# Two-layer backbone with gated recurrent mixer, softmax attention mixer and feed-forward blocks

A Trainium2 kernel in Tile, and a series of changes to it. Each change is traced through the code, then its result is given.

The kernel keeps five 128-token tiles of the residual stream `x` in SBUF and runs mixers and feed-forward blocks over them, with layer norms between. Products with the split weights are formed by `mm3` from a high and a low float32r part, three matmuls into one PSUM bank, and `fold` adds the gated bank to `x`. In `mixer_ab`, `intra` forms the attention inside chunks, `chain` carries a state over 64-token chunks in each direction, `inter` adds the state terms to the same `o` bank, and `finish` normalises that bank into the `ots` blocks that `out_proj` multiplies. TensorE does the matmuls and transposes, while VectorE and ScalarE evacuate PSUM and, with GpSimd, combine. Tile pools with fixed slot counts per tag, and the semaphores that Tile derives from reads and writes, order the work, with some `tc.issue_after` edges.

## The inputs

The reference program's inputs, by name, type and shape:

~~~text
x_prompt: float32 [1, 128, 1024]
x_sample: float32 [1, 512, 1024]
state_hgrn: float32 [1, 1, 2, 4, 128, 128]
state_gla: float32 [1, 1, 2, 4, 64, 128]
cache_k: float32 [1, 1, 128, 4, 64]
cache_v: float32 [1, 1, 128, 4, 64]
c: float32 [1, 1024]
c_ctx: float32 [1024]
w_mod: float32 [2, 1024, 9216]
b_mod: float32 [2, 9216]
ln_g: float32 [2, 3, 1024]
ln_b: float32 [2, 3, 1024]
ffn_w1: float32 [2, 2, 1024, 2816]
ffn_w3: float32 [2, 2, 1024, 2816]
ffn_w2: float32 [2, 2, 2816, 1024]
w_in_ab: float32 [1, 1024, 4128]
hgrn_lb: float32 [2, 2, 512]
gla_gate_up: float32 [1, 2, 16, 256]
gla_gate_b: float32 [1, 2, 256]
norm_a: float32 [1, 128]
norm_b: float32 [1, 128]
w_out_ab: float32 [1, 1024, 1024]
w_qkv_c: float32 [1, 1024, 1536]
sink_c: float32 [1, 16]
w_out_c: float32 [1, 1024, 1024]
~~~

## The kernel

This version passes the check below. Parts that the changes do not touch are left out, as marked.

~~~python
import math
from contextlib import ExitStack, nullcontext
import numpy as np
import concourse.bass as bass
import concourse.tile as tile
from concourse import mybir
from concourse._compat import with_exitstack
F32 = mybir.dt.float32
F32R = mybir.dt.float32r
BF16 = mybir.dt.bfloat16
U8 = mybir.dt.uint8
AF = mybir.ActivationFunctionType
ALU = mybir.AluOpType
AX = mybir.AxisListType
P = 128
D = 1024
KT = D // P
NTT = 5
NTOK = NTT * P
FF = 2816
FT = FF // P
ALPHA = 4.0 ** 0.25
LN_EPS = 1e-5
RMS_EPS = 1e-6
DOWN = {1: (0, 1), 3: (2,), 4: (3, 4), 6: (5, 6), 8: (7, 8), 10: (9, 10)}
DOWN_DIRECT = {4: (0, 1, 2, 3), 9: (4, 5, 6, 7, 8), 10: (9, 10)}
PLAIN = 2
HALF = NTOK // 2
NCH = NTOK // 64
@with_exitstack
def tile_backbone(ctx, tc, A):
    nc = tc.nc
    PS = bass.MemoryType.PSUM
    const = ctx.enter_context(tc.tile_pool(name="const", bufs=1))
    xp = ctx.enter_context(tc.tile_pool(name="xp", bufs=1))
    hp = ctx.enter_context(tc.tile_pool(name="hp", bufs=1))
    gp = ctx.enter_context(tc.tile_pool(name="gp", bufs=1))
    lnp = ctx.enter_context(tc.tile_pool(name="lnp", bufs=2))
    rawp = ctx.enter_context(tc.tile_pool(name="rawp", bufs=2))
    wp = ctx.enter_context(tc.tile_pool(name="wp", bufs=4))
    sm = ctx.enter_context(tc.tile_pool(name="sm", bufs=4))
    pst = ctx.enter_context(tc.tile_pool(name="pst", bufs=2, space=PS))
    def cload(name, shape, src, dt=F32):
        t = const.tile(shape, dt, name=name)
        nc.gpsimd.dma_start(t, src)
        return t
    self32 = lnp.tile([4, 2, P], F32, tag="hf", name="self32")
    nc.sync.dma_start(self32, A["sel"])
    ident = cload("ident", [P, P], A["ident"])
    x = [xp.tile([P, D], F32, name=f"x{t}") for t in range(NTT)]
    sel = const.tile([4, 2, P], F32R, name="sel")
    nc.scalar.copy(sel, self32)
    mhalf = const.tile([P, 8], F32, name="mhalf")
# ... lines 54 to 56 left out
    modc = [const.tile([P, 2, 72], F32, name=f"modc{l}") for l in range(2)]
    state = {}
    def after_pow(on=True):
        return tc.issue_after(state["pow"]) if on and "pow" in state else nullcontext()
    def pow_mhalf(dst, src, n):
        state["pow"] = nc.gpsimd.tensor_tensor(dst, src, mhalf[:, 0:n], op=ALU.pow).ins
    def split(raw, dst):
        nc.scalar.copy(dst[:, 0], raw)
        nc.vector.tensor_tensor(dst[:, 1], raw, dst[:, 0].bitcast(F32), op=ALU.subtract)
    def wunit(src, pool=None):
        raw = rawp.tile([P, D], F32, tag="raw", name="raw")
        nc.sync.dma_start(raw, src)
        w = (pool or wp).tile([P, 2, D], F32R, tag="w", name="w")
        split(raw, w)
        return w
    def mm3(out, lhi, llo, rhi, rlo, start, stop, **kw):
        nc.tensor.matmul(out, lhi, rhi, start=start, stop=False, **kw)
        nc.tensor.matmul(out, lhi, rlo, start=False, stop=False, **kw)
        nc.tensor.matmul(out, llo, rhi, start=False, stop=stop, **kw)
    hcur = {}
    def new_h():
        hcur["h"] = hp.tile([P, 2, KT, NTOK], F32R, tag="h", name="h")
    def mod_dot(l, ch, raw, cb, mp, vs=(0, 1)):
        for v in vs:
            j = mp.tile([P, D], BF16, tag="junk", name="junk")
            nc.vector.scalar_tensor_tensor(j, raw, 1.0, cb[v], op0=ALU.mult, op1=ALU.mult,
                                           accum_out=modc[l][:, v, ch:ch + 1])
    def mod_chunk(l, ch, cb, mp):
        raw = lnp.tile([P, D], F32, tag="hf", name="mraw")
        with after_pow():
            nc.sync.dma_start(raw, A["wmod"][l, ch])
        mod_dot(l, ch, raw, cb, mp)
    def mod_part_done(l, part):
        sl = slice(part * 8, part * 8 + 8)
        for v in range(2):
            nc.vector.tensor_tensor(modc[l][:, v, sl], modc[l][:, v, sl], bmod[:, l, sl], op=ALU.add)
    def gate_tile(l, part, half, pool=None):
        g = gp.tile([P, 2, D], F32, tag="gate", name="gate")
        gs = sm.tile([P, 8, 2, 2], F32R, tag="gs", name="gs", bufs=1)
        for v in range(2):
            col = modc[l][:, v, part * 8:part * 8 + 8]
            nc.scalar.copy(gs[:, :, v, 0], col)
            nc.vector.tensor_tensor(gs[:, :, v, 1], col, gs[:, :, v, 0].bitcast(F32), op=ALU.subtract)
        for q in range(2):
            if pool is None:
                row = lnp.tile([4, 512], F32R, tag="hf", name="grow")
            else:
                row = pool.tile([4, 512], F32R, tag="junk", name="grow")
            pt = pst.tile([4, 512], F32, tag="t", name="gpt")
            for i in range(4):
                nc.tensor.transpose(pt[:, i * P:(i + 1) * P],
                                    gs[:, q * 4 + i].rearrange("p a b -> p (a b)").bitcast(F32), ident)
            nc.scalar.copy(row, pt)
            for v in range(2):
                ps = pst.tile([P, 512], F32, tag="t", name="gps")
                nc.tensor.matmul(ps, sel[:, v], row, start=True, stop=True)
                nc.scalar.activation(g[:, v, q * 512:(q + 1) * 512], ps, AF.Copy, scale=0.5 if half else 1.0)
        return g
    abc = [const.tile([P, 2, 2, KT], F32, name=f"abc{i}") for i in range(2)]
    def affine_cols(i, l, part_shift, part_scale, ln):
        ab = abc[i]
        for v in range(2):
            s = modc[l][:, v, part_scale * 8:part_scale * 8 + 8]
            sh = modc[l][:, v, part_shift * 8:part_shift * 8 + 8]
            gcol, bcol = lncol[:, 0, ln], lncol[:, 1, ln]
            nc.vector.scalar_tensor_tensor(ab[:, v, 0], s, 1.0, gcol, op0=ALU.add, op1=ALU.mult)
            nc.vector.scalar_tensor_tensor(ab[:, v, 1], s, 1.0, bcol, op0=ALU.add, op1=ALU.mult)
            nc.vector.tensor_tensor(ab[:, v, 1], ab[:, v, 1], sh, op=ALU.add)
        return ab
    def to_hidden(t, src, ab, quarters=(0, 1)):
# ... lines 127 to 129 left out
        hf = lnp.tile([P, KT, P], F32, tag="hf", name="hf")
        for q in quarters:
            ps = pst.tile([P, 4, P], F32, tag="t", name="trps")
# ... lines 133 to 135 left out
            for i in range(4):
                k = q * 4 + i
                nc.scalar.activation(hf[:, k], ps[:, i], AF.Identity,
                                     bias=ab[:, v, 1, k:k + 1], scale=ab[:, v, 0, k:k + 1])
            qs = slice(q * 4, q * 4 + 4)
            hi = h[:, 0, qs, sl]
            if q == 0 and len(quarters) == 2:
                nc.scalar.copy(hi, hf[:, qs])
            else:
                nc.vector.tensor_copy(hi, hf[:, qs])
            nc.vector.tensor_tensor(h[:, 1, qs, sl], hf[:, qs], hi.bitcast(F32), op=ALU.subtract)
    def ln_rows(ln, pool, tag, bufs):
        rows = []
        for i in range(2):
            t = pool.tile([P, D], F32, tag=tag, name="lnbc", bufs=bufs)
# ... lines 151 to 154 left out
    def half_stats(t, dh):
        if t not in stats:
            stats[t] = sm.tile([P, 2, 6], F32, tag=f"bst{t}", name=f"bst{t}", bufs=1)
        nc.vector.bn_stats(stats[t][:, dh], x[t][:, dh * 512:(dh + 1) * 512])
    def layer_norm(t, ab, rows=None, out=None, hidden=True):
        xt = x[t]
        mv = sm.tile([P, 2], F32, tag="mv", name="mv")
        ve = sm.tile([P, 1], F32, tag="ve", name="ve")
        if t in stats:
            nc.vector.bn_aggr(mv, stats.pop(t))
            nc.vector.tensor_scalar(ve, mv[:, 1:2], LN_EPS, None, op0=ALU.add)
        else:
            nm = sm.tile([P, 1], F32, tag="nmr", name="nmr")
            j = rows[2].tile([P, D], BF16, tag="junk", name="junk")
            nc.scalar.activation(j, xt, AF.Copy, accum_out=mv[:, 0:1])
            nc.vector.tensor_scalar(nm, mv[:, 0:1], -1.0 / D, None, op0=ALU.mult)
            nc.vector.tensor_scalar(mv[:, 0:1], mv[:, 0:1], 1.0 / D, None, op0=ALU.mult)
            j = rows[2].tile([P, D], BF16, tag="junk", name="junk")
            nc.scalar.activation(j, xt, AF.Square, bias=nm, accum_out=mv[:, 1:2])
            nc.vector.tensor_scalar(ve, mv[:, 1:2], 1.0 / D, LN_EPS, op0=ALU.mult, op1=ALU.add)
        rs = sm.tile([P, 1], F32, tag="rs", name="rs")
        pow_mhalf(rs, ve, 1)
        if out is None:
            nm = sm.tile([P, 1], F32, tag="nmr", name="nmr")
            nc.vector.tensor_scalar(nm, mv[:, 0:1], rs, -1.0, op0=ALU.mult, op1=ALU.mult)
            for h in range(2):
                sl = slice(h * 512, h * 512 + 512)
                nc.scalar.activation(xt[:, sl], xt[:, sl], AF.Identity, bias=nm, scale=rs)
            if hidden:
                to_hidden(t, xt, ab)
            return
        for h in range(2):
            sl = slice(h * 512, h * 512 + 512)
            nc.vector.scalar_tensor_tensor(xt[:, sl], xt[:, sl], mv[:, 0:1], rows[0][:, sl],
                                           op0=ALU.subtract, op1=ALU.mult)
        for h in range(2):
            sl = slice(h * 512, h * 512 + 512)
            if t < 4:
                nc.scalar.activation(xt[:, sl], xt[:, sl], AF.Copy, scale=rs)
                nc.gpsimd.tensor_tensor(xt[:, sl], xt[:, sl], rows[1][:, sl], op=ALU.add)
            else:
                nc.vector.scalar_tensor_tensor(xt[:, sl], xt[:, sl], rs, rows[1][:, sl], op0=ALU.mult, op1=ALU.add)
            nc.sync.dma_start(out[:, sl], xt[:, sl])
    def ln_affine(ln):
        rows = {}
        def one(i, t):
            if i not in rows:
                rows[i] = lnp.tile([P, D], F32, tag="hf", name="lnbc")
                nc.sync.dma_start(rows[i], A["lnrow"][ln, i].unsqueeze(0).to_broadcast([P, D]))
            for h in range(2):
                sl = slice(h * 512, h * 512 + 512)
                nc.vector.tensor_tensor(x[t][:, sl], x[t][:, sl], rows[i][:, sl], op=(ALU.mult, ALU.add)[i])
        return [lambda i=i, t=t: one(i, t) for i in range(2) for t in range(NTT)]
    def fold(t, dh, ps, gate, first, last, eng=None):
        sl = slice(dh * 512, dh * 512 + 512)
        v = 1 if t == 4 else 0
        tmp = sm.tile([P, 512], F32, tag="ftmp", name="ftmp", bufs=2)
        state["dve"] = nc.vector.tensor_tensor(tmp, ps, gate[:, v, sl], op=ALU.mult).ins
        if first:
            nc.vector.scalar_tensor_tensor(x[t][:, sl], x[t][:, sl], ALPHA, tmp, op0=ALU.mult, op1=ALU.add)
        else:
            (eng or nc.vector).tensor_tensor(x[t][:, sl], x[t][:, sl], tmp, op=ALU.add)
        if last:
            half_stats(t, dh)
    def start(cp, gq, psu, raws, product):
        early = {(0, 4): 0, (1, 1): 1, (1, 2): 2}
        crow = lnp.tile([4, D], F32, tag="hf", name="crow")
        nc.sync.dma_start(crow, A["crow"])
        cc = sm.tile([P, KT, 2], F32, tag="cc", name="cc", bufs=1)
        nc.scalar.dma_start(cc, A["ccol"])
        flat = [wp.tile([P, 2, D], F32R, tag="w", name="wst").rearrange("p a b -> p (a b)") for _ in range(4)]
        flat += [gq.tile([P, 2 * 2 * NTOK], F32R, tag="g", name="gst")[:, :2 * D] for _ in range(4)]
# ... lines 227 to 241 left out
        for v in range(2):
            t = cp.tile([P, D], F32, tag="cb", name="cb", bufs=2)
            for q in range(2):
                ps = psu.tile([P, 512], F32, tag="u", name="cbps")
# ... lines 246 to 251 left out
        for q in range(2):
            ps = psu.tile([P, 512], F32, tag="u", name="mps")
# ... lines 254 to 259 left out
            row = lnp.tile([2, 512], F32, tag="hf", name="mrow")
            nc.scalar.copy(row, ps[0:2])
            pt = pst.tile([P, 4, 2], F32, tag="t", name="mpt")
# ... lines 263 to 276 left out
    lbr = const.tile([P, 2, 2, 4], F32, name="lbr")
    nc.gpsimd.dma_start(lbr, A["hgrn_lb"])
    lb = const.tile([P, 2, 2, 4], F32, name="lb")
    mx = sm.tile([P, 2, 4], F32, tag="lbm", name="lbm")
# ... lines 281 to 288 left out
    def ffn_direct(li, gate_spec, fillers, nxt, ln):
        with ExitStack() as c2:
            rawp2 = c2.enter_context(tc.tile_pool(name="rawp2", bufs=2))
            gq = c2.enter_context(tc.tile_pool(name="gq", bufs=6))
            et = c2.enter_context(tc.tile_pool(name="et", bufs=2))
            cp = c2.enter_context(tc.tile_pool(name="cp", bufs=1))
            psu = c2.enter_context(tc.tile_pool(name="psu", bufs=6, space=PS))
            cb = []
            for v in range(2 if li > 0 else 0):
                t = cp.tile([P, D], F32, tag="cb", name="cb", bufs=2)
# ... lines 299 to 304 left out
            def rawtile(src):
                count["raw"] += 1
                t = (rawp if count["raw"] % 4 in (1, 2) else rawp2).tile([P, D], F32, tag="raw", name="raw")
                nc.sync.dma_start(t, src)
                return t
            def first_raws(j):
                for i in range(2):
                    first[i, j] = rawtile(A["w13"][li, 0, i, j])
            def wsplit(raw, home=None):
                if home is None:
                    w = wp.tile([P, 2, D], F32R, tag="w", name="w")
                else:
                    w = home.tile([P, 2, 2, NTOK], F32R, tag="g", name="gw").rearrange("p a b c -> p (a b c)")
# ... lines 318 to 320 left out
            NP = FT // 2
# ... lines 322 to 330 left out
            def up(p, gt):
                ws, banks = {}, {}
                h = hcur["h"]
                def unit(i, j):
                    if (i, j) not in ws:
                        ws[i, j] = wsplit(first[i, j] if (p, li) == (0, 0) else rawtile(A["w13"][li, p, i, j]))
                    return ws[i, j]
                def part(g, i, j):
                    w = unit(i, j)
                    for m in range(2):
                        if j == 0:
                            banks[g, i, m] = psu.tile([P, 512], F32, tag="u", name="aps")
                        for k in range(4):
                            o = m * 512 + k * P
                            r = h[:, :, 4 * j + k, g * HALF:(g + 1) * HALF]
                            mm3(banks[g, i, m][:, :HALF], w[:, 0, o:o + P], w[:, 1, o:o + P], r[:, 0], r[:, 1],
                                j + k == 0, j == 1 and k == 3)
# ... lines 348 to 366 left out
                for n, (g, i) in enumerate(order):
                    for j in range(1 if n < early else 0, 2):
                        part(g, i, j)
                    v = et.tile([P, HALF], F32, tag="s", name="s")
# ... lines 371 to 383 left out
            def down(pairs, gs):
                n = len(pairs)
                for dh in range(2):
                    banks = [psu.tile([P, 512], F32, tag="u", name="bps") for _ in range(NTT)]
# ... lines 388 to 396 left out
            def down_last(pairs, gs):
# ... lines 398 to 404 left out
                for t in range(NTT):
                    for dh in range(2):
                        bank = psu.tile([P, 512], F32, tag="u", name="bps")
# ... lines 408 to 414 left out
            def product(n):
                if n == 0:
                    gts[0] = gq.tile([P, 2, 2, NTOK], F32R, tag="g", name="g")
# ... lines 418 to 421 left out
            for p in range(NP):
                if p not in gts:
                    gts[p] = gq.tile([P, 2, 2, NTOK], F32R, tag="g", name="g")
# ... lines 425 to 435 left out
    def ffn_last(li, gate_spec, ln, outs):
        with ExitStack() as c2:
            rawp2 = c2.enter_context(tc.tile_pool(name="rawp2", bufs=2))
            tq = c2.enter_context(tc.tile_pool(name="tq", bufs=1))
            gq = c2.enter_context(tc.tile_pool(name="gq", bufs=2))
            et = c2.enter_context(tc.tile_pool(name="et", bufs=1))
            cp = c2.enter_context(tc.tile_pool(name="cp", bufs=1))
            psu = c2.enter_context(tc.tile_pool(name="psu", bufs=6, space=PS))
            count = {"raw": 0}
            def rawtile(src):
                count["raw"] += 1
                t = (rawp if count["raw"] % 4 in (1, 2) else rawp2).tile([P, D], F32, tag="raw", name="raw")
# ... lines 448 to 450 left out
            tt = tq.tile([P, 6 * 4 * HALF], F32R, tag="t", name="tt").rearrange("p (j a k n) -> p j a k n", j=3, a=2, k=4)
            R = {"B11": h[:, :, 0:4, 0:HALF], "B21": h[:, :, 4:8, 0:HALF], "B22": h[:, :, 4:8, HALF:],
                 "T1": h[:, :, 0:4, HALF:], "T2": tt[:, 0], "T3": tt[:, 1], "T4": tt[:, 2]}
            def wsplit(raw):
                w = wp.tile([P, 2, D], F32R, tag="w", name="w")
                split(raw, w)
                return w
            def temp(tag="m"):
                return et.tile([P, HALF], F32, tag=tag, name=tag, bufs=4 if tag == "m" else 2)
# ... lines 460 to 487 left out
            def plain(p, gt, extra):
# ... lines 489 to 493 left out
                def part(g, i, j):
                    w = ws[i, j]
                    for m in range(2):
                        if j == 0:
                            banks[g, i, m] = psu.tile([P, 512], F32, tag="u", name="aps")
                        for k in range(4):
                            o = m * 512 + k * P
                            r = h[:, :, 4 * j + k, g * HALF:(g + 1) * HALF]
                            mm3(banks[g, i, m][:, :HALF], w[:, 0, o:o + P], w[:, 1, o:o + P], r[:, 0], r[:, 1],
                                j + k == 0, j == 1 and k == 3)
# ... lines 504 to 514 left out
            def pair(p, gt, lead):
# ... lines 516 to 518 left out
                X, Y, Z = {}, {}, {}
                def comb(dst, a, b, op):
                    (nc.vector if lead else nc.gpsimd).tensor_tensor(dst, a, b, op=op)
                def prods(banks, w, name, start):
                    for m in range(2):
                        if start:
                            banks[m] = psu.tile([P, 512], F32, tag="u", name="aps")
                        r = R[name]
                        for k in range(4):
                            o = m * 512 + k * P
                            mm3(banks[m][:, :HALF], w[:, 0, o:o + P], w[:, 1, o:o + P], r[:, 0, k], r[:, 1, k],
                                start and k == 0, k == 3, skip_group_check=True)
                def add(dst, a, b, op=ALU.add):
                    nc.vector.tensor_tensor(dst, a, b, op=op)
                def hidden(a, b, i, j):
# ... lines 534 to 545 left out
                def m6_done():
                    for m in range(2):
                        add(u2[m], Y[m][:, :HALF], m1[m])
                def summed(v, banks, i, j):
                    for m in range(2):
                        add(v[m], v[m], banks[m][:, :HALF])
# ... lines 552 to 591 left out
            NP = FT // 2
            def down(pairs, gs):
# ... lines 594 to 600 left out
                def part(t, dh, s):
                    if s == 0:
                        banks[t, dh] = psu.tile([P, 512], F32, tag="u", name="bps")
                    w, g = us[dh][s], gs[s]
                    for i in range(2):
                        o = i * 512
                        mm3(banks[t, dh], g[:, 0, i, t * P:(t + 1) * P], g[:, 1, i, t * P:(t + 1) * P],
                            w[:, 0, o:o + 512], w[:, 1, o:o + 512], s + i == 0, s == n - 1 and i == 1)
# ... lines 609 to 612 left out
                early = 0 if n == 1 else 2 if last else 4
                for t, dh in order[:early]:
                    part(t, dh, 0)
                for i, (t, dh) in enumerate(order):
                    for s in range(1 if i < early else 0, n):
                        part(t, dh, s)
                    pool = dh == 0 if last else n > 1 or i % 2 == 0
                    fold(t, dh, banks[t, dh], gates[0], pairs[0] == 0, last and t == 4, nc.gpsimd if pool else None)
                    if last and dh == 1:
                        layer_norm(t, None, rows, outs[t])
            gts = {}
            gates = []
            for p in range(NP):
                gts[p] = gt = gq.tile([P, 2, 2, NTOK], F32R, tag="g", name="g")
# ... lines 627 to 638 left out
    def mods(l, parts):
        fl = []
        for p in parts:
            for ch in range(8):
# ... lines 643 to 646 left out
                fl.append(f)
        return fl
    def out_proj(src, ots, gate, first, psp, tag, last=False, ab=None, home=None):
        us = {kt: wunit(src[kt], home if i < 2 else None) for i, kt in enumerate(ots)}
        for t in range(NTT):
            sl = slice(t * P, (t + 1) * P)
            for dh in range(2):
                ps = psp.tile([P, 512], F32, tag=tag, name="ops")
                for i, (kt, (hi, lo)) in enumerate(ots.items()):
                    mm3(ps, hi[:, sl], lo[:, sl], us[kt][:, 0, dh * 512:dh * 512 + 512],
                        us[kt][:, 1, dh * 512:dh * 512 + 512], i == 0, i == len(ots) - 1)
                fold(t, dh, ps, gate, first, last)
            if last:
                layer_norm(t, ab)
    def proj_fm(w, psp, tag, evac, groups=(0, 1)):
        h = hcur["h"]
        for g in groups:
            sl = slice(g * HALF, (g + 1) * HALF)
            ps = psp.tile([P, 512], F32, tag=tag, name="pps")
            for k in range(KT):
                mm3(ps[:, :HALF], w[:, 0, k * P:(k + 1) * P], w[:, 1, k * P:(k + 1) * P],
                    h[:, 0, k, sl], h[:, 1, k, sl], k == 0, k == KT - 1)
            evac(ps[:, :HALF], g * HALF, HALF)
    def proj_tm(ws, psp, tag, evac, tiles=range(NTT)):
        h = hcur["h"]
        for t in tiles:
            ps = psp.tile([P, 512], F32, tag=tag, name="pps")
            for k in range(KT):
                w = ws[k // 4]
                o = (k % 4) * 256
                mm3(ps[:, :256], h[:, 0, k, t * P:(t + 1) * P], h[:, 1, k, t * P:(t + 1) * P],
                    w[:, 0, o:o + 256], w[:, 1, o:o + 256], k == 0, k == KT - 1)
            evac(ps[:, :256], t)
    def mixer_ab(nxt, ln):
        with ExitStack() as c2:
            c1 = c2.enter_context(tc.tile_pool(name="mc1", bufs=1))
            tp = c2.enter_context(tc.tile_pool(name="mtp", bufs=1))
            vsp = c2.enter_context(tc.tile_pool(name="vsp", bufs=1))
            c3 = c2.enter_context(ExitStack())
            ep = c3.enter_context(tc.tile_pool(name="mep", bufs=1))
            psp = c2.enter_context(tc.tile_pool(name="psp", bufs=2, space=PS))
            psc = c2.enter_context(tc.tile_pool(name="psc", bufs=2, space=PS))
            pso = c2.enter_context(tc.tile_pool(name="pso", bufs=2, space=PS))
            masks, ats = [], []
            rsm = c1.tile([P, NTOK + 64], BF16, name="rsm")
            nrm = c1.tile([P, 2], F32, name="nrm")
            gub = c1.tile([P, 2, 2], F32, name="gub")
# ... lines 694 to 696 left out
            def setup_tiles():
                nc.gpsimd.memset(rsm, 1.0)
                nc.gpsimd.memset(rsm.rearrange("p (c t) -> p c t", t=64)[:, :, 0:1], 0.0)
                for d in range(2):
                    m = c1.tile([P, 512], U8, name=f"mk{d}")
                    mf = lnp.tile([P, 512], F32, tag="hf", name="mf")
# ... lines 703 to 705 left out
                for d in range(2):
                    a = c1.tile([P, 512], F32, name=f"ats{d}")
# ... lines 708 to 711 left out
            def scan_unit(q, k, la, d, scale):
# ... lines 713 to 720 left out
                qd = tp.tile([P, NTOK], F32, tag="qd", name="qd", bufs=4)
                nc.scalar.activation(qd, la, AF.Exp, scale=scale)
                nc.vector.tensor_tensor(qd, qd, q, op=ALU.mult)
                ki = ep.tile([P, NTOK], F32, tag="ki", name="ki", bufs=2)
                nc.scalar.activation(ki, la, AF.Exp, scale=-scale)
                nc.vector.tensor_tensor(ki, ki, k, op=ALU.mult)
                eb = tp.tile([P, NCH], F32, tag="eb", name="eb", bufs=4)
                nc.scalar.activation(eb, bv[:, :, last], AF.Exp, scale=scale)
                ku = ep.tile([P, NTOK], F32, tag="ku", name="ku", bufs=1)
# ... lines 730 to 733 left out
                kt = ep.tile([P, NTT, P], F32, tag="kt", name="kt", bufs=3)
                for q4, n in ((0, 4), (4, 1)):
                    ps = pst.tile([P, 4, P], F32, tag="t", name="kps")
                    for i in range(n):
                        t = q4 + i
                        nc.tensor.transpose(ps[:, i], ku[:, t * P:(t + 1) * P], ident)
                    nc.scalar.copy(kt[:, q4:q4 + n], ps[:, :n])
                return qd, ki, kt, eb
            def intra(units, r0, rn, v, h, t0, n):
                for d in range(2):
                    qd, ki = units[d][0], units[d][1]
                    ps = psc.tile([P, 4, P], F32, tag="c", name="atps")
                    for i in range(n):
                        sl = slice((t0 + i) * P, (t0 + i + 1) * P)
                        nc.tensor.matmul(ps[:, i], ki[r0:r0 + rn, sl], qd[r0:r0 + rn, sl], start=i == 0,
                                         stop=i == n - 1, skip_group_check=True)
                    nc.vector.copy_predicated(ats[d][:, :n * P], masks[d][:, :n * P],
                                              ps[:, :n].rearrange("p a b -> p (a b)"))
                att = tp.tile([P, 4, P], F32, tag="att", name="att", bufs=2)
                nc.vector.tensor_tensor(att[:, :n].rearrange("p a b -> p (a b)"),
                                        ats[0][:, :n * P], ats[1][:, :n * P], op=ALU.add)
                o = pso.tile([P, 4, P], F32, tag="o", name="o")
                for i in range(n):
                    nc.tensor.matmul(o[:, i], att[:, i], v[:, t0 + i, h * P:(h + 1) * P], start=i == 0, stop=False,
                                     skip_group_check=True)
                return o
            def chain(order, d, S, heads, unit, done):
                _, _, kt, eb = unit
                upd_chunks = order if done is not None else order[:-1]
                upd, states = {}, {}
                for par in range(2):
                    cs = [c for c in upd_chunks if c % 2 == par]
                    ps = psc.tile([P, 4, P], F32, tag="c", name="ups")
                    rows = slice(par * 64, par * 64 + 64)
                    for i, c in enumerate(cs):
                        for (r0, rn, h, v) in heads:
                            nc.tensor.matmul(ps[r0:r0 + rn, i], kt[rows, c // 2, r0:r0 + rn],
                                             v[rows, c // 2, h * P:(h + 1) * P],
                                             start=i == 0, stop=i == len(cs) - 1, skip_group_check=True)
                        upd[c] = ps[:, i]
                for c in order:
                    states[c] = S
                    if c in upd:
                        Sn = tp.tile([P, P], F32, tag="S", name="Sn", bufs=11)
                        if S is None:
                            nc.vector.tensor_copy(Sn, upd[c])
                        else:
                            nc.vector.scalar_tensor_tensor(Sn, S, eb[:, c:c + 1], upd[c], op0=ALU.mult, op1=ALU.add)
                        S = Sn
                if done is not None:
                    done(d, S)
                return states
            def inter(order, states, heads, unit, outs, t0):
                for c in order[::-1]:
                    if states[c] is None:
                        continue
                    for (r0, rn, h, v), o in zip(heads, outs):
                        p0 = (c % 2) * 64
                        nc.tensor.matmul(o[p0:p0 + 64, c // 2 - t0], unit[0][r0:r0 + rn, c * 64:c * 64 + 64],
                                         states[c][r0:r0 + rn], start=False, stop=False, skip_group_check=True)
            def finish(o, t0, n, h, sg, w, hi, lo):
                sq = tp.tile([P, 4, P], F32, tag="att", name="sq", bufs=2)
                nc.scalar.activation(sq[:, :n], o[:, :n], AF.Square)
                ss = sm.tile([P, 4], F32, tag="ss", name="ss")
                nc.vector.tensor_reduce(ss[:, :n], sq[:, :n], op=ALU.add, axis=AX.X)
                nc.vector.tensor_scalar(ss[:, :n], ss[:, :n], 1.0 / P, RMS_EPS, op0=ALU.mult, op1=ALU.add)
                rs = sm.tile([P, 4], F32, tag="rs4", name="rs4")
                pow_mhalf(rs[:, :n], ss[:, :n], n)
                on = tp.tile([P, 4, P], F32, tag="att", name="on", bufs=2)
                nc.vector.tensor_tensor(on[:, :n], o[:, :n], rs[:, :n].unsqueeze(2).to_broadcast([P, n, P]),
                                        op=ALU.mult)
                nc.vector.tensor_tensor(on[:, :n], on[:, :n], sg[:, t0:t0 + n, h * P:(h + 1) * P], op=ALU.mult)
                tps = pst.tile([P, 4, P], F32, tag="t", name="otps")
                for i in range(n):
                    nc.tensor.transpose(tps[:, i], on[:, i], ident)
                sl = slice(t0 * P, (t0 + n) * P)
                src = tps[:, :n].rearrange("p a b -> p (a b)")
                nc.scalar.activation(hi[:, sl], src, AF.Copy, scale=w)
                nc.vector.scalar_tensor_tensor(lo[:, sl], src, w, hi[:, sl].bitcast(F32), op0=ALU.mult,
                                               op1=ALU.subtract)
# ... lines 814 to 822 left out
            def silu(dst, ps):
                nc.scalar.activation(dst, ps, AF.Abs)
                nc.scalar.activation(dst, dst, AF.Exp, scale=-1.0)
                nc.scalar.activation(dst, dst, AF.Ln, bias=1.0)
                nc.vector.scalar_tensor_tensor(dst, ps, 0.0, dst, op0=ALU.min, op1=ALU.subtract)
                nc.scalar.activation(dst, dst, AF.Exp)
                nc.vector.tensor_tensor(dst, dst, ps, op=ALU.mult)
            def V(pi):
                v = vsl[pi] = vsp.tile([P, NTT, 256], F32, tag="vv", name="v", bufs=3)
                ws = [wunit(A["win_tm"][pi * 4 + i]) for i in range(2)]
                def value_evac(ps, t):
                    if pi < 2:
                        silu(v[:, t], ps)
                    else:
                        nc.scalar.copy(v[:, t], ps)
                    if pi == 1:
                        aff[5 + t]()
                proj_tm(ws, psp, "p", value_evac)
            def SG(pi):
                sg = sgl[pi] = vsp.tile([P, NTT, 256], F32, tag="vv", name="sg", bufs=3)
                ws = [wunit(A["win_tm"][pi * 4 + 2 + i]) for i in range(2)]
                def gate_evac(ps, t):
                    silu(sg[:, t], ps)
                    if pi == 0:
                        aff[t]()
                proj_tm(ws, psp, "p", gate_evac)
            def PA(h):
                s0 = tp.tile([P, 2, P], F32, tag="s0", name="s0", bufs=2)
                nc.gpsimd.dma_start(s0, A["state_hgrn"][:, h].rearrange("s p e -> p s e"))
                st0[h] = s0
                ks, las, fs, mns, todo = [], [], [], [], []
                for d in range(2):
                    w = wunit(A["win_fm"][h * 3 + d])
                    f = tp.tile([P, NTOK], F32, tag="f", name="f", bufs=2)
                    mn = ep.tile([P, NTOK], F32, tag="ku" if d == 0 else "q", name="mn", bufs=1)
                    def ev(ps, o, n, f=f, mn=mn):
                        nc.scalar.activation(f[:, o:o + n], ps, AF.Abs)
                        nc.vector.tensor_scalar(mn[:, o:o + n], ps, 0.0, None, op0=ALU.min)
                    if h == 0:
                        proj_fm(w, psp, "p", ev, (0,))
                        todo.append((w, ev))
                    else:
                        proj_fm(w, psp, "p", ev)
                    fs.append(f)
                    mns.append(mn)
                for w, ev in todo:
                    proj_fm(w, psp, "p", ev, (1,))
                if h == 0:
                    setup()
                for d in range(2):
                    f = fs[d]
                    nc.scalar.activation(f, f, AF.Exp, scale=-1.0)
                    nc.scalar.activation(f, f, AF.Ln, bias=1.0)
                    nc.vector.tensor_tensor(f, mns[d], f, op=ALU.subtract)
                    nc.scalar.activation(f, f, AF.Exp)
                    nc.vector.tensor_scalar(f, f, lb[:, 1, d, h:h + 1], lb[:, 0, d, h:h + 1],
                                            op0=ALU.mult, op1=ALU.add)
                    k = tp.tile([P, NTOK], F32, tag="k", name="k", bufs=2)
                    nc.scalar.activation(k, f, AF.Identity, scale=-1.0, bias=1.0)
                    ks.append(k)
                    las.append(f)
                w = wunit(A["win_fm"][h * 3 + 2])
                q = ep.tile([P, NTOK], F32, tag="q", name="q", bufs=1)
                proj_fm(w, psp, "p", lambda ps, o, n: nc.scalar.copy(q[:, o:o + n], ps))
                for d in range(2):
                    nc.scalar.activation(las[d], las[d], AF.Ln)
                un[h] = [scan_unit(q, ks[d], las[d], d, 1.0) for d in range(2)]
            def PB(pj):
                s0 = tp.tile([P, 2, P], F32, tag="s0", name="s0", bufs=2)
# ... lines 892 to 895 left out
                gup = ep.tile([P, 2, P], F32, tag="gup", name="gup", bufs=1)
                nc.gpsimd.dma_start(gup, A["gate_up"][:, :, pj * P:(pj + 1) * P].rearrange("s p n -> p s n"))
                if pj == 0:
                    w = wunit(A["win_fm"][16])
                    keep["bz"] = lnp.tile([P, NTOK], F32, tag="hf", name="bz")
                    proj_fm(w, psp, "p", lambda ps, o, n: nc.scalar.copy(keep["bz"][:, o:o + n], ps))
                las, mns = [], []
                for d in range(2):
                    la = tp.tile([P, NTOK], F32, tag="f", name="la", bufs=2)
                    mn = ep.tile([P, NTOK], F32, tag="ku" if d == 0 else "q", name="mn", bufs=1)
                    for g in range(2):
                        sl = slice(g * HALF, (g + 1) * HALF)
                        ps = psp.tile([P, 512], F32, tag="p", name="lps")
# ... lines 909 to 921 left out
                k = tp.tile([P, NTOK], F32, tag="k", name="k", bufs=2)
                proj_fm(w, psp, "p", lambda ps, o, n: nc.scalar.copy(k[:, o:o + n], ps))
                w = wunit(A["win_fm"][12 + pj * 2])
                q = ep.tile([P, NTOK], F32, tag="q", name="q", bufs=1)
                proj_fm(w, psp, "p", lambda ps, o, n: nc.scalar.activation(q[:, o:o + n], ps, AF.Copy, scale=0.125))
                un[4 + pj] = [scan_unit(q, k, las[d], d, 1.0 / 16.0) for d in range(2)]
            def heads_of(u):
                if u < 4:
                    return [(0, P, u % 2, vsl[u // 2])]
                return [(0, 64, 0, vsl[u - 2]), (64, 64, 1, vsl[u - 2])]
            def saver(u):
                def save(d, S):
                    if u < 4:
                        nc.gpsimd.dma_start(A["new_hgrn"][d, u], S)
                    else:
                        o = 2 * (u - 4)
                        nc.gpsimd.dma_start(A["new_gla"][d, o:o + 2].rearrange("h p e -> (h p) e"), S)
                return save
            def C(u, sample):
                t0, n, order = (0, 4, samp) if sample else (4, 1, prom)
                heads = heads_of(u)
                outs = [intra(un[u], r0, rn, v, h, t0, n) for (r0, rn, h, v) in heads]
                states = [chain(order[d], d, st0[u][:, d] if sample else None, heads, un[u][d],
                                None if sample else saver(u)) for d in range(2)]
                for d in range(2):
                    inter(order[d], states[d], heads, un[u][d], outs, t0)
                opened[u, sample] = outs
            def F(u, sample):
                pi = u // 2 if u < 4 else u - 2
                t0, n = (0, 4) if sample else (4, 1)
                if pi not in ots:
                    ots[pi] = {}
                    tags = ("f", "k", "f", "k") if pi == 3 else ("ot",) * 4
                    for h in range(2):
                        ots[pi][2 * pi + h] = [tp.tile([P, NTOK], F32R, tag=tags[2 * h + i], name="ot",
                                                       bufs=2 if pi == 3 else 4) for i in range(2)]
                for (r0, rn, h, v), o in zip(heads_of(u), opened.pop((u, sample))):
                    finish(o, t0, n, h, sgl[pi], nrm[:, pi // 2:pi // 2 + 1], *ots[pi][2 * pi + h])
            def DD(pi):
                out_proj(A["wout_ab"], ots[pi], keep["gate"], pi == 0, psp, "p")
            def CF(u, sample):
                C(u, sample)
                F(u, sample)
            PA(0)
            keep["gate"] = gate_tile(0, 5, False)
            V(0)
            C(0, True)
            SG(0)
            F(0, True)
            CF(0, False)
            PA(1)
            C(1, True)
# ... lines 974 to 995 left out
            C(5, True)
            SG(3)
            F(5, True)
            CF(5, False)
            ab = affine_cols(*nxt)
            new_h()
            c3.close()
            home = c3.enter_context(tc.tile_pool(name="wlast", bufs=2))
            out_proj(A["wout_ab"], {**ots[2], **ots[3]}, keep["gate"], False, psp, "p", True, ab, home)
    def mixer_c(nxt, ln):
        with ExitStack() as c2:
            c1 = c2.enter_context(tc.tile_pool(name="cc1", bufs=1))
            tp = c2.enter_context(tc.tile_pool(name="ctp", bufs=1))
            psu = c2.enter_context(tc.tile_pool(name="psu", bufs=6, space=PS))
            tab = c1.tile([P, 2, 4, 64], F32, name="tab")
            nc.gpsimd.dma_start(tab, A["rope"])
            mkl = tp.tile([P, 2, P], F32, tag="qst", name="mkl", bufs=1)
            nc.gpsimd.dma_start(mkl, A["mask_c"])
            mk = c1.tile([P, 2, P], BF16, name="mk")
            nc.vector.tensor_copy(mk, mkl)
            idb = c1.tile([P, P], BF16, name="idb")
            nc.vector.tensor_copy(idb, ident)
            idr = c1.tile([P, P], F32R, name="idr")
            nc.vector.tensor_copy(idr, ident)
            snk = c1.tile([P, 2, 16], F32, name="snk")
            nc.gpsimd.dma_start(snk[:, 0], A["sink"].unsqueeze(0).to_broadcast([P, 16]))
            nc.vector.tensor_scalar(snk[:, 1], snk[:, 0], -1.0, None, op0=ALU.mult)
            kS = c1.tile([P, 4, 2, 6, P], F32R, name="kS")
            vt = c1.tile([P, 6, 256], F32, name="vt")
            POS = {0: 0, 1: 1, 2: 2, "c": 3, 3: 4, "p": 5}
            def rope(dst, ps, t):
                cos = tab[:, 0, t:t + 1].to_broadcast([P, 4, 64])
                nc.vector.tensor_tensor(dst, ps, cos, op=ALU.mult)
                tmp = tp.tile([P, 4, 64], F32, tag="rt", name="rt", bufs=2)
# ... lines 1030 to 1036 left out
            def keys(kr, pos):
                ks = tp.tile([P, 4, 2, P], F32R, tag="pr", name="kst", bufs=2)
# ... lines 1039 to 1042 left out
                for q in range(2):
                    ps = pst.tile([P, 4, P], F32R, tag="t", name="ktp")
# ... lines 1045 to 1048 left out
            kc = tp.tile([P, 4, 64], F32, tag="kr", name="kc", bufs=2)
# ... lines 1050 to 1053 left out
            def k_evac(ps, t):
                kr = tp.tile([P, 4, 64], F32, tag="kr", name="kr", bufs=2)
# ... lines 1056 to 1076 left out
            def stage_a(u):
# ... lines 1078 to 1081 left out
                ps = psu.tile([P, 512], F32, tag="u", name="qps")
# ... lines 1083 to 1088 left out
                qr = tp.tile([P, 4, 64], F32, tag="qr", name="qr", bufs=1)
# ... lines 1090 to 1093 left out
                qs = tp.tile([P, 4, P], F32R, tag="qst", name="qst", bufs=1)
# ... lines 1095 to 1097 left out
            def stage_a2(u):
                qs = qsts.pop(u)
                tps = pst.tile([P, 4, P], F32R, tag="t", name="qtp")
                for i in range(4):
                    nc.tensor.transpose(tps[:, i], qs[:, i], idr)
                qSs[u] = tp.tile([P, 4, P], F32R, tag="qS", name="qS", bufs=3)
                nc.scalar.copy(qSs[u], tps)
            def stage_b(u, e):
                j, t = divmod(u, NTT)
                blks = blocks[t]
                W = len(blks) * P
# ... lines 1109 to 1115 left out
                pr = tp.tile([P, 2, 512], F32, tag="pr", name="pr", bufs=2)
                prs[u, e] = pr
                mx = sm.tile([P, 2], F32, tag="mx", name="mx")
                banks = []
                for i in range(2):
                    ps = psu.tile([P, 512], F32, tag="u", name="sps")
# ... lines 1122 to 1137 left out
                nm = sm.tile([P, 2], F32, tag="nm", name="nm")
                nc.vector.scalar_tensor_tensor(nm, mx, -0.125, nsk, op0=ALU.mult, op1=ALU.min)
                es = sm.tile([P, 2], F32, tag="es", name="es")
                nc.vector.tensor_tensor(es, psk, nm, op=ALU.add)
                nc.scalar.activation(es, es, AF.Exp)
                rsum = sm.tile([P, 2], F32, tag="rsum", name="rsum")
# ... lines 1144 to 1150 left out
            def stage_c(u, e):
                nb = len(blocks[u % NTT])
                pr = prs.pop((u, e))
                pT = tp.tile([P, 4, 2, P], F32, tag="pT", name="pT", bufs=3)
                for i in range(2):
                    tps = psu.tile([P, 4, P], F32, tag="u", name="ptp")
# ... lines 1157 to 1160 left out
            def stage_c2(u):
# ... lines 1162 to 1165 left out
                po = psu.tile([P, 512], F32, tag="u", name="po")
# ... lines 1167 to 1172 left out
                ot = tp.tile([P, 2, 2, P], F32R, tag="ot", name="ot", bufs=2)
# ... lines 1174 to 1176 left out
            def stage_d(u):
# ... lines 1178 to 1184 left out
                for dh in range(2):
                    ps = psu.tile([P, 512], F32, tag="u", name="ops")
# ... lines 1187 to 1192 left out
            NU = 4 * NTT
# ... lines 1194 to 1221 left out
_OUTS = [("y_prompt", (128, 1024)), ("y_sample", (512, 1024)), ("new_hgrn", (2, 4, 128, 128)),
         ("new_gla", (2, 4, 64, 128)), ("new_k", (128, 4, 64)), ("new_v", (128, 4, 64))]
def _layout(i):
# ... lines 1225 to 1247 left out
    def tm(m, c0):
        u = m[:, c0:c0 + 256].reshape(2, 4, P, 256).transpose(0, 2, 1, 3).reshape(2, P, D)
        return [u[0], u[1]]
# ... lines 1251 to 1286 left out
    a["mask_fb"] = f(np.stack([np.tile(same & (m <= l), (1, 4)), np.tile(same & (m >= l), (1, 4))]))
# ... lines 1288 to 1298 left out
def kernel(**inputs):
# ... lines 1300 to 1303 left out
    A = {}
    for name, arr in _layout({k: np.asarray(v) for k, v in inputs.items()}).items():
        arrays[f"in_{name}"] = arr
        A[name] = nc.dram_tensor(f"in_{name}", arr.shape, mybir.dt.from_np(arr.dtype), kind="ExternalInput").ap()
    for name, shape in _OUTS:
        A[name] = nc.dram_tensor(f"out_{name}", shape, F32, kind="ExternalOutput").ap()
# ... lines 1310 to 1317 left out
~~~

## The check

Each version is built for the chip and then run in the instruction-level simulator with its race detector on. The run must end, and the outputs must be finite and agree with the reference within bounds. A version can fail by a data race (a PSUM bank conflict among them), a semaphore race, a deadlock, NaN or inf, wrong values, a read of memory that it has not written, or a refusal by the build. The simulator fills memory that was never written with NaN and refuses most reads of bytes that still belong to an earlier tile. Tile gives a tile its slot at its first write; tiles of one tag take their slots in the order in which the code first writes them, while other ready work may be reordered; a deadlock over slots is found when the kernel is built.

## Change 1, to the kernel above

~~~diff
--- before.py
+++ after.py
@@ -646,17 +646,33 @@
                         mod_part_done(l, p)
                 fl.append(f)
         return fl
-    def out_proj(src, ots, gate, first, psp, tag, last=False, ab=None, home=None):
-        us = {kt: wunit(src[kt], home if i < 2 else None) for i, kt in enumerate(ots)}
-        for t in range(NTT):
+    def out_proj(src, blocks, gate, first, psp, tag, last=False, ab=None, home=None, ready=()):
+        us = {kt: wunit(src[kt]) for kt in ready}
+        order = [(t, dh) for t in range(NTT) for dh in range(2)]
+        nopen = 2 if ready else 0
+        banks = {}
+        def part(t, dh, kts, ots, start, stop):
+            if start:
+                banks[t, dh] = psp.tile([P, 512], F32, tag=tag, name="ops")
             sl = slice(t * P, (t + 1) * P)
-            for dh in range(2):
-                ps = psp.tile([P, 512], F32, tag=tag, name="ops")
-                for i, (kt, (hi, lo)) in enumerate(ots.items()):
-                    mm3(ps, hi[:, sl], lo[:, sl], us[kt][:, 0, dh * 512:dh * 512 + 512],
-                        us[kt][:, 1, dh * 512:dh * 512 + 512], i == 0, i == len(ots) - 1)
-                fold(t, dh, ps, gate, first, last)
-            if last:
+            for i, kt in enumerate(kts):
+                hi, lo = ots[kt]
+                mm3(banks[t, dh], hi[:, sl], lo[:, sl], us[kt][:, 0, dh * 512:dh * 512 + 512],
+                    us[kt][:, 1, dh * 512:dh * 512 + 512], start and i == 0, stop and i == len(kts) - 1)
+        for t, dh in order[:nopen]:
+            part(t, dh, list(ready), ready, True, False)
+        yield
+        if last:
+            ab = ab()
+            new_h()
+        ots = blocks()
+        for kt in ots:
+            if kt not in us:
+                us[kt] = wunit(src[kt], home() if home else None)
+        for i, (t, dh) in enumerate(order):
+            part(t, dh, [kt for kt in ots if i >= nopen or kt not in ready], ots, i >= nopen, True)
+            fold(t, dh, banks[t, dh], gate, first, last)
+            if last and dh == 1:
                 layer_norm(t, ab)
     def proj_fm(w, psp, tag, evac, groups=(0, 1)):
         h = hcur["h"]
@@ -826,25 +842,25 @@
                 nc.scalar.activation(dst, dst, AF.Ln, bias=1.0)
                 nc.vector.scalar_tensor_tensor(dst, ps, 0.0, dst, op0=ALU.min, op1=ALU.subtract)
                 nc.scalar.activation(dst, dst, AF.Exp)
-                nc.vector.tensor_tensor(dst, dst, ps, op=ALU.mult)
+                return nc.vector.tensor_tensor(dst, dst, ps, op=ALU.mult).ins
             def V(pi):
                 v = vsl[pi] = vsp.tile([P, NTT, 256], F32, tag="vv", name="v", bufs=3)
                 ws = [wunit(A["win_tm"][pi * 4 + i]) for i in range(2)]
                 def value_evac(ps, t):
-                    if pi < 2:
-                        silu(v[:, t], ps)
-                    else:
+                    if pi >= 2:
                         nc.scalar.copy(v[:, t], ps)
-                    if pi == 1:
-                        aff[5 + t]()
+                        return
+                    with tc.issue_after(silu(v[:, t], ps)):
+                        if pi == 1:
+                            aff[5 + t]()
                 proj_tm(ws, psp, "p", value_evac)
             def SG(pi):
                 sg = sgl[pi] = vsp.tile([P, NTT, 256], F32, tag="vv", name="sg", bufs=3)
                 ws = [wunit(A["win_tm"][pi * 4 + 2 + i]) for i in range(2)]
                 def gate_evac(ps, t):
-                    silu(sg[:, t], ps)
-                    if pi == 0:
-                        aff[t]()
+                    with tc.issue_after(silu(sg[:, t], ps)):
+                        if pi == 0:
+                            aff[t]()
                 proj_tm(ws, psp, "p", gate_evac)
             def PA(h):
                 s0 = tp.tile([P, 2, P], F32, tag="s0", name="s0", bufs=2)
@@ -958,15 +974,16 @@
                 for (r0, rn, h, v), o in zip(heads_of(u), opened.pop((u, sample))):
                     finish(o, t0, n, h, sgl[pi], nrm[:, pi // 2:pi // 2 + 1], *ots[pi][2 * pi + h])
             def DD(pi):
-                out_proj(A["wout_ab"], ots[pi], keep["gate"], pi == 0, psp, "p")
+                for _ in out_proj(A["wout_ab"], lambda: ots[pi], keep["gate"], pi == 0, psp, "p"):
+                    pass
             def CF(u, sample):
                 C(u, sample)
                 F(u, sample)
             PA(0)
             keep["gate"] = gate_tile(0, 5, False)
             V(0)
+            SG(0)
             C(0, True)
-            SG(0)
             F(0, True)
             CF(0, False)
             PA(1)
@@ -995,13 +1012,15 @@
             V(3)
             C(5, True)
             SG(3)
+            last = out_proj(A["wout_ab"], lambda: {**ots[2], **ots[3]}, keep["gate"], False, psp, "p", True,
+                            lambda: affine_cols(*nxt), lambda: keep["home"], ots[2])
+            next(last)
             F(5, True)
             CF(5, False)
-            ab = affine_cols(*nxt)
-            new_h()
             c3.close()
-            home = c3.enter_context(tc.tile_pool(name="wlast", bufs=2))
-            out_proj(A["wout_ab"], {**ots[2], **ots[3]}, keep["gate"], False, psp, "p", True, ab, home)
+            keep["home"] = c3.enter_context(tc.tile_pool(name="wlast", bufs=2))
+            for _ in last:
+                pass
     def mixer_c(nxt, ln):
         with ExitStack() as c2:
             c1 = c2.enter_context(tc.tile_pool(name="cc1", bufs=1))
~~~

The change turns `out_proj` into a generator that accumulates the `ots[2]` products of its first two banks before `F(5, True)`, moves `SG(0)` ahead of `C(0, True)`, and queues the `aff` work behind `silu`. Two things are to be checked: whether both open `psp` banks stay untouched until their closing matmuls, and whether `home()` is first called only after `keep["home"]` is set.

`psp` has `bufs=2`, and `order[:nopen]` is (0, 0) and (0, 1), so `next(last)` takes both "p" slots. Each tile is 512 float32 columns, one whole bank, and only the first matmul of its first `mm3` carries `start`. Between the `yield` and the resumption come `F(5, True)` and `CF(5, False)`. There `finish` writes PSUM through `pst`, and `intra`, `chain` and `inter` use `psc` and `pso`; none names a "p" tile. On resumption `start` is `i >= nopen`, False for both banks, and only blocks 6 and 7 are multiplied. The Trainium skill's page on PSUM says that a matmul without `first_mm` adds where the bits are set, so these add to the open sums. The third bank then waits for `fold` of the first.

`home()` stands below the `yield`, and `next(last)` stops at the `yield` after loading blocks 4 and 5 into `wp`. `keep["home"]` is assigned before `for _ in last:` resumes the body. Blocks 6 and 7 then take the two `wlast` slots. `DD` passes no `home`, and its loop drains the generator.

Verdict: it passes the check.

Result: the version passed the check.

## Change 2, on top of change 1

~~~diff
--- before.py
+++ after.py
@@ -646,10 +646,9 @@
                         mod_part_done(l, p)
                 fl.append(f)
         return fl
-    def out_proj(src, blocks, gate, first, psp, tag, last=False, ab=None, home=None, ready=()):
-        us = {kt: wunit(src[kt]) for kt in ready}
+    def out_proj(src, blocks, gate, first, psp, tag, last=False, ab=None, home=None, opened=(), ready=()):
+        us = {kt: wunit(src[kt], home if i < 2 else None) for i, kt in enumerate(ready)}
         order = [(t, dh) for t in range(NTT) for dh in range(2)]
-        nopen = 2 if ready else 0
         banks = {}
         def part(t, dh, kts, ots, start, stop):
             if start:
@@ -659,7 +658,7 @@
                 hi, lo = ots[kt]
                 mm3(banks[t, dh], hi[:, sl], lo[:, sl], us[kt][:, 0, dh * 512:dh * 512 + 512],
                     us[kt][:, 1, dh * 512:dh * 512 + 512], start and i == 0, stop and i == len(kts) - 1)
-        for t, dh in order[:nopen]:
+        for t, dh in order[:len(opened)]:
             part(t, dh, list(ready), ready, True, False)
         yield
         if last:
@@ -668,9 +667,9 @@
         ots = blocks()
         for kt in ots:
             if kt not in us:
-                us[kt] = wunit(src[kt], home() if home else None)
+                us[kt] = wunit(src[kt])
         for i, (t, dh) in enumerate(order):
-            part(t, dh, [kt for kt in ots if i >= nopen or kt not in ready], ots, i >= nopen, True)
+            part(t, dh, [kt for kt in ots if i >= len(opened) or kt not in ready], ots, i >= len(opened), True)
             fold(t, dh, banks[t, dh], gate, first, last)
             if last and dh == 1:
                 layer_norm(t, ab)
@@ -1012,13 +1011,14 @@
             V(3)
             C(5, True)
             SG(3)
+            C(5, False)
+            c3.close()
+            home = c3.enter_context(tc.tile_pool(name="wlast", bufs=2))
             last = out_proj(A["wout_ab"], lambda: {**ots[2], **ots[3]}, keep["gate"], False, psp, "p", True,
-                            lambda: affine_cols(*nxt), lambda: keep["home"], ots[2])
+                            lambda: affine_cols(*nxt), home, [(psp, "p"), (psp, "p"), (psc, "c"), (psc, "c")], ots[2])
             next(last)
             F(5, True)
-            CF(5, False)
-            c3.close()
-            keep["home"] = c3.enter_context(tc.tile_pool(name="wlast", bufs=2))
+            F(5, False)
             for _ in last:
                 pass
     def mixer_c(nxt, ln):
~~~

The change moves `C(5, False)` and `c3.close()` ahead of `F(5, True)`, opens four banks of the last `out_proj` before its `yield`, and puts the `ots[2]` weights in `wlast`. Two things are to be checked: whether `C(5, False)` can obtain its `"o"` and `"att"` slots while the tiles of `C(5, True)` await `F(5, True)`, and whether the four opened banks can all obtain slots from `psp`.

`pso` has `bufs=2`. For `u` = 5 `heads_of` returns two heads, so `C(5, True)` leaves two `o` tiles holding both slots until `finish` in `F(5, True)` has read them. `C(5, False)` now stands before that. Its two `intra` calls write two `att` tiles, tag "att" with `bufs=2`, and each is released only by the matmuls that read `att[:, i]` into a new `o`. `finish` begins by writing `sq`, also tag "att", which the code writes after those two.

The circle closes: `sq` waits for an "att" slot, 2 of 2 held; each holder waits for an "o" slot, 2 of 2 held; each "o" holder waits for `finish`, whose first instruction writes `sq`.

The list `opened` is used only through `len(opened)`: `part` takes every bank from `psp`, so four banks meet two "p" slots. The third waits for `fold` of the first, whose closing products need block 6 from `F(5, True)`. That wait is no circle by itself, but it hangs on the `finish` that cannot start. The build finds no instruction able to proceed.

Verdict: it deadlocks.

Result: the version deadlocked.

~~~text
DeadlockException: Deadlock detected!
Tile o_8399 (needed by I-8400, InstMatmult from kernel.py::772) is waiting for a slot of tag 'o' (without tag= or offset=, a tile's tag is its name) of pool 'pso' (bufs=2); all of that tag's slots are held by o_8109, o_8128.
Tile sq_8483 (needed by I-8484, InstActivation from kernel.py::811) is waiting for a slot of tag 'att' of pool 'mtp' (bufs=2); all of that tag's slots are held by att_8397, att_8407.
Tile ops_8465 (needed by I-8466, InstMatmult from kernel.py::73) is waiting for a slot of tag 'p' of pool 'psp' (bufs=2); all of that tag's slots are held by ops_8451, ops_8458.
[cut]
~~~

## Change 3, on top of change 1

~~~diff
--- before.py
+++ after.py
@@ -756,37 +756,48 @@
                     nc.scalar.copy(kt[:, q4:q4 + n], ps[:, :n])
                 return qd, ki, kt, eb
             def intra(units, r0, rn, v, h, t0, n):
-                for d in range(2):
+                banks = [psc.tile([P, 4, P], F32, tag="c", name="atps") for _ in range(2)]
+                ins = None
+                for d in (1, 0):
                     qd, ki = units[d][0], units[d][1]
-                    ps = psc.tile([P, 4, P], F32, tag="c", name="atps")
-                    for i in range(n):
-                        sl = slice((t0 + i) * P, (t0 + i + 1) * P)
-                        nc.tensor.matmul(ps[:, i], ki[r0:r0 + rn, sl], qd[r0:r0 + rn, sl], start=i == 0,
-                                         stop=i == n - 1, skip_group_check=True)
+                    with tc.issue_after(ins) if ins else nullcontext():
+                        for i in range(n):
+                            sl = slice((t0 + i) * P, (t0 + i + 1) * P)
+                            last = nc.tensor.matmul(banks[d][:, i], ki[r0:r0 + rn, sl], qd[r0:r0 + rn, sl],
+                                                    start=i == 0, stop=i == n - 1, skip_group_check=True).ins
+                    ins = last
+                for d in (1, 0):
                     nc.vector.copy_predicated(ats[d][:, :n * P], masks[d][:, :n * P],
-                                              ps[:, :n].rearrange("p a b -> p (a b)"))
+                                              banks[d][:, :n].rearrange("p a b -> p (a b)"))
                 att = tp.tile([P, 4, P], F32, tag="att", name="att", bufs=2)
                 nc.vector.tensor_tensor(att[:, :n].rearrange("p a b -> p (a b)"),
                                         ats[0][:, :n * P], ats[1][:, :n * P], op=ALU.add)
                 o = pso.tile([P, 4, P], F32, tag="o", name="o")
-                for i in range(n):
-                    nc.tensor.matmul(o[:, i], att[:, i], v[:, t0 + i, h * P:(h + 1) * P], start=i == 0, stop=False,
-                                     skip_group_check=True)
-                return o
+                def put():
+                    for i in range(n):
+                        nc.tensor.matmul(o[:, i], att[:, i], v[:, t0 + i, h * P:(h + 1) * P], start=i == 0,
+                                         stop=False, skip_group_check=True)
+                return o, put
             def chain(order, d, S, heads, unit, done):
                 _, _, kt, eb = unit
                 upd_chunks = order if done is not None else order[:-1]
                 upd, states = {}, {}
-                for par in range(2):
+                banks = [psc.tile([P, 4, P], F32, tag="c", name="ups") for _ in range(2)]
+                ins = None
+                for par in (1, 0):
                     cs = [c for c in upd_chunks if c % 2 == par]
-                    ps = psc.tile([P, 4, P], F32, tag="c", name="ups")
+                    ps = banks[par]
                     rows = slice(par * 64, par * 64 + 64)
-                    for i, c in enumerate(cs):
-                        for (r0, rn, h, v) in heads:
-                            nc.tensor.matmul(ps[r0:r0 + rn, i], kt[rows, c // 2, r0:r0 + rn],
-                                             v[rows, c // 2, h * P:(h + 1) * P],
-                                             start=i == 0, stop=i == len(cs) - 1, skip_group_check=True)
-                        upd[c] = ps[:, i]
+                    with tc.issue_after(ins) if ins else nullcontext():
+                        for i, c in enumerate(cs):
+                            for (r0, rn, h, v) in heads:
+                                last = nc.tensor.matmul(ps[r0:r0 + rn, i], kt[rows, c // 2, r0:r0 + rn],
+                                                        v[rows, c // 2, h * P:(h + 1) * P],
+                                                        start=i == 0, stop=i == len(cs) - 1,
+                                                        skip_group_check=True).ins
+                            upd[c] = ps[:, i]
+                    ins = last if cs else ins
+                state["ups"] = ins
                 for c in order:
                     states[c] = S
                     if c in upd:
@@ -805,8 +816,10 @@
                         continue
                     for (r0, rn, h, v), o in zip(heads, outs):
                         p0 = (c % 2) * 64
-                        nc.tensor.matmul(o[p0:p0 + 64, c // 2 - t0], unit[0][r0:r0 + rn, c * 64:c * 64 + 64],
-                                         states[c][r0:r0 + rn], start=False, stop=False, skip_group_check=True)
+                        ins = nc.tensor.matmul(o[p0:p0 + 64, c // 2 - t0], unit[0][r0:r0 + rn, c * 64:c * 64 + 64],
+                                               states[c][r0:r0 + rn], start=False, stop=False,
+                                               skip_group_check=True).ins
+                return ins
             def finish(o, t0, n, h, sg, w, hi, lo):
                 sq = tp.tile([P, 4, P], F32, tag="att", name="sq", bufs=2)
                 nc.scalar.activation(sq[:, :n], o[:, :n], AF.Square)
@@ -959,8 +972,13 @@
                 outs = [intra(un[u], r0, rn, v, h, t0, n) for (r0, rn, h, v) in heads]
                 states = [chain(order[d], d, st0[u][:, d] if sample else None, heads, un[u][d],
                                 None if sample else saver(u)) for d in range(2)]
-                for d in range(2):
-                    inter(order[d], states[d], heads, un[u][d], outs, t0)
+                with tc.issue_after(state["ups"]):
+                    for _, put in outs:
+                        put()
+                outs = [o for o, _ in outs]
+                ins = inter(order[1], states[1], heads, un[u][1], outs, t0)
+                with tc.issue_after(ins):
+                    inter(order[0], states[0], heads, un[u][0], outs, t0)
                 opened[u, sample] = outs
             def F(u, sample):
                 pi = u // 2 if u < 4 else u - 2
~~~

The change issues direction 1 before direction 0 in `intra` and `inter`, odd chunks before even in `chain`, and delays the `att` matmuls until after `state["ups"]`. Two things are to be checked: whether the eleven `"S"` buffers suffice for both chains' states until `inter` reads them in the new order, and whether each `put()` starts its `o` bank before any `inter` matmul accumulates there.

Tag "S" has `bufs=11`. A sample covers `n` = 4 tiles, eight 64-row chunks, and `upd_chunks` is `order[:-1]`, so each `chain` call writes 7 `Sn`. `C` calls `chain` for direction 0 first: 7 slots. Direction 1 takes the remaining 4, and its fifth `Sn` needs a slot back. Direction 0's states are released only by `inter(order[0], states[0], heads, un[u][0], outs, t0)`, which now stands under `tc.issue_after(ins)`, with `ins` the last matmul of direction 1's `inter`.

That `inter` walks `order[::-1]`, so its first matmul reads the seventh `Sn` of direction 1. All its matmuls for a head write one `o` bank, which Tile serialises, so `ins` comes behind that first one. The circle closes: the fifth `Sn` waits for direction 0's `inter`, that for `ins`, `ins` for the seventh `Sn`, and the seventh for the fifth.

Besides its `att` and its "o" slot, each `put()` waits for `state["ups"]`, whose matmuls need no further "S" slot, and it is traced before both `inter` calls, so its `start=i == 0` comes first. That place holds, but the build deadlocks on "S".

Verdict: it deadlocks.

Result: the version deadlocked.

~~~text
DeadlockException: Deadlock detected!
Tile s0_5799 (needed by I-5800, InstDMACopy from kernel.py::880) is waiting for a slot of tag 's0' (without tag= or offset=, a tile's tag is its name) of pool 'mtp' (bufs=2); all of that tag's slots are held by s0_4453, s0_5235.
Tile gup_7764 (needed by I-7765, InstDMACopy from kernel.py::926) is waiting for a slot of tag 'gup' (without tag= or offset=, a tile's tag is its name) of pool 'mep' (bufs=1); all of that tag's slots are held by gup_6995.
Tile atps_5192 (needed by I-5193, InstMatmult from kernel.py::766) is waiting for a slot of tag 'c' of pool 'psc' (bufs=2); all of that tag's slots are held by ups_5127, ups_5128.
[cut]
~~~

## Change 4, to the kernel above

~~~diff
--- before.py
+++ after.py
@@ -740,15 +740,19 @@
                     nc.scalar.copy(kt[:, q4:q4 + n], ps[:, :n])
                 return qd, ki, kt, eb
             def intra(units, r0, rn, v, h, t0, n):
-                for d in range(2):
+                banks = [psc.tile([P, 4, P], F32, tag="c", name="atps") for _ in range(2)]
+                ins = None
+                for d in (1, 0):
                     qd, ki = units[d][0], units[d][1]
-                    ps = psc.tile([P, 4, P], F32, tag="c", name="atps")
-                    for i in range(n):
-                        sl = slice((t0 + i) * P, (t0 + i + 1) * P)
-                        nc.tensor.matmul(ps[:, i], ki[r0:r0 + rn, sl], qd[r0:r0 + rn, sl], start=i == 0,
-                                         stop=i == n - 1, skip_group_check=True)
+                    with tc.issue_after(ins) if ins else nullcontext():
+                        for i in range(n):
+                            sl = slice((t0 + i) * P, (t0 + i + 1) * P)
+                            last = nc.tensor.matmul(banks[d][:, i], ki[r0:r0 + rn, sl], qd[r0:r0 + rn, sl],
+                                                    start=i == 0, stop=i == n - 1, skip_group_check=True).ins
+                    ins = last
+                for d in (1, 0):
                     nc.vector.copy_predicated(ats[d][:, :n * P], masks[d][:, :n * P],
-                                              ps[:, :n].rearrange("p a b -> p (a b)"))
+                                              banks[d][:, :n].rearrange("p a b -> p (a b)"))
                 att = tp.tile([P, 4, P], F32, tag="att", name="att", bufs=2)
                 nc.vector.tensor_tensor(att[:, :n].rearrange("p a b -> p (a b)"),
                                         ats[0][:, :n * P], ats[1][:, :n * P], op=ALU.add)
~~~

The change makes `intra` name both `atps` tiles first, issue the matmuls of direction 1 before those of direction 0 with `tc.issue_after`, and only then run the two `copy_predicated` calls. Two things are to be checked: whether both `atps` tiles can hold the two `psc` slots at once without a circular wait, and whether each `ats[d]` is filled from the finished `banks[d]` under `masks[d]`.

`psc` has `bufs=2`, and each `atps` tile of [P, 4, P] float32 fills one bank. Direction 1's matmuls write `banks[1]` first, then direction 0's write `banks[0]`, behind them by `tc.issue_after(ins)`. The slots come from earlier `atps` or `ups` tiles, whose readers are earlier `copy_predicated` calls and `Sn` updates. An update can wait for an "S" slot, since a sample makes 14 `Sn` against 11. `inter` of direction 0 frees those, using its states and `o` but no "c" slot. The new edge ties only matmuls of one `intra` call, later to earlier, so nothing that frees the slots these two tiles wait for stands behind it. A second head's pair waits for the first head's two copies, which need no further bank.

In the copy loop `d` indexes `ats[d]`, `masks[d]` and `banks[d]` together, and the matmuls into `banks[d]` read `units[d]`. Each copy reads all `n` columns, so Tile makes it wait for all `n` matmuls of that bank. Each bank has its own `start=i == 0`, so neither clears the other. The add into `att` reads both `ats` after both copies.

Verdict: it passes the check.

Result: the version passed the check.
